# Broadcasting the first pre-norm gain by a four-row load and a Vector shuffle, with re-sized PE warm-up

A Trainium2 kernel in Tile, reviewed for correctness before it was run.

## The reference

~~~python
import jax, jax.numpy as jnp
from jax import lax
import numpy as np
D_MODEL = 1024
BATCH = 1
SEQ = 512
DEPTH = 1
MIX_WIDTH = D_MODEL
CONV_WIDTH = MIX_WIDTH // 2
CONV_GROUPS = 8
CONV_K = 3
MLSTM_HEADS = 4
MLSTM_V_DIM = (MIX_WIDTH - CONV_WIDTH) // MLSTM_HEADS
MLSTM_QK_DIM = MLSTM_V_DIM // 2
CHUNK = 128
D_FF = 2816
FFN_RESIDUAL_SCALE = 0.5
EPS = 1e-6
NEG_INF = -1e30
IN_SIZES = (CONV_WIDTH, CONV_WIDTH, CONV_WIDTH,
            MLSTM_HEADS * MLSTM_QK_DIM, MLSTM_HEADS * MLSTM_QK_DIM,
            MLSTM_HEADS * MLSTM_V_DIM, MLSTM_HEADS * MLSTM_V_DIM,
            2 * MLSTM_HEADS, 2 * MLSTM_HEADS)
W_IN_COLS = sum(IN_SIZES)
kernel_name = "hybrid_conv_mlstm_macaron_sandwich_encoder"
def rmsnorm(x, g):
    x32 = x.astype(jnp.float32)
    y = x32 * lax.rsqrt(jnp.mean(x32 * x32, axis=-1, keepdims=True) + EPS)
    return (y * g.astype(jnp.float32)).astype(x.dtype)
def swiglu(x, w_in, w_out):
    gate, up = jnp.split(x @ w_in, 2, axis=-1)
    return (jax.nn.silu(gate) * up) @ w_out
def mlstm_chunkwise(q, k, v, li, lf):
    B, H, S, DK = q.shape
    DV = v.shape[-1]
    NC = S // CHUNK
    q = q.reshape(B, H, NC, CHUNK, DK)
    k = k.reshape(B, H, NC, CHUNK, DK)
    v = v.reshape(B, H, NC, CHUNK, DV)
    li = li.reshape(B, H, NC, CHUNK)
    lf = lf.reshape(B, H, NC, CHUNK)
    b = jnp.cumsum(lf, axis=-1)
    g = b[..., -1]
    causal = jnp.tril(jnp.ones((CHUNK, CHUNK), dtype=bool))
    D = jnp.where(causal, b[..., :, None] - b[..., None, :] + li[..., None, :], NEG_INF)
    m_intra = jnp.max(D, axis=-1)
    w = g[..., None] - b + li
    m_chunk = jnp.max(w, axis=-1)
    e = jnp.exp(w - m_chunk[..., None])
    C_chunk = jnp.einsum('bhcl,bhclk,bhclv->bhckv', e, k, v)
    n_chunk = jnp.einsum('bhcl,bhclk->bhck', e, k)
    def step(carry, inp):
        C, n, m = carry
        g_c, Cc, nc, mc = inp
        m_new = jnp.maximum(g_c + m, mc)
        a = jnp.exp(g_c + m - m_new)
        s = jnp.exp(mc - m_new)
        C_new = a[..., None, None] * C + s[..., None, None] * Cc
        n_new = a[..., None] * n + s[..., None] * nc
        return (C_new, n_new, m_new), (C, n, m)
    init = (jnp.zeros((B, H, DK, DV), jnp.float32),
            jnp.zeros((B, H, DK), jnp.float32),
            jnp.full((B, H), NEG_INF, jnp.float32))
    xs = (jnp.moveaxis(g, 2, 0), jnp.moveaxis(C_chunk, 2, 0),
          jnp.moveaxis(n_chunk, 2, 0), jnp.moveaxis(m_chunk, 2, 0))
    _, (C_prev, n_prev, m_prev) = lax.scan(step, init, xs)
    C_prev = jnp.moveaxis(C_prev, 0, 2)
    n_prev = jnp.moveaxis(n_prev, 0, 2)
    m_prev = jnp.moveaxis(m_prev, 0, 2)
    m_inter = b + m_prev[..., None]
    m_t = jnp.maximum(m_inter, m_intra)
    P = jnp.exp(D - m_t[..., None]) * jnp.einsum('bhctk,bhcsk->bhcts', q, k)
    inter = jnp.exp(m_inter - m_t)
    numer = inter[..., None] * jnp.einsum('bhctk,bhckv->bhctv', q, C_prev) \
        + jnp.einsum('bhcts,bhcsv->bhctv', P, v)
    denom = inter * jnp.einsum('bhctk,bhck->bhct', q, n_prev) + jnp.sum(P, axis=-1)
    h = numer / jnp.maximum(jnp.abs(denom), jnp.exp(-m_t))[..., None]
    return h.reshape(B, H, S, DV)
def mixer(xn, w_in, conv_w, conv_b, gate_i_bias, gate_f_bias, head_gain, w_out):
    Bsz, S, _ = xn.shape
    H, DK, DV = MLSTM_HEADS, MLSTM_QK_DIM, MLSTM_V_DIM
    split_points = [int(p) for p in np.cumsum(IN_SIZES)[:-1]]
    bg, cg, hc, q, k, v, o, ig, fg = jnp.split(xn @ w_in, split_points, axis=-1)
    u = cg * hc
    u = lax.conv_general_dilated(u, conv_w[:, None, :].astype(u.dtype), window_strides=(1,),
                                 padding=[(1, 1)], dimension_numbers=('NWC', 'WIO', 'NWC'),
                                 feature_group_count=CONV_WIDTH)
    y_conv = bg * (u + conv_b.astype(u.dtype))
    def heads(t, d):
        return t.reshape(Bsz, S, H, d).transpose(0, 2, 1, 3).astype(jnp.float32)
    qh = heads(q, DK) * (DK ** -0.5)
    kh = heads(k, DK)
    vh = heads(v, DV)
    li = (ig.astype(jnp.float32) + gate_i_bias.astype(jnp.float32)).reshape(Bsz, S, 2, H).transpose(2, 0, 3, 1)
    lf = jax.nn.log_sigmoid(fg.astype(jnp.float32) + gate_f_bias.astype(jnp.float32)).reshape(Bsz, S, 2, H).transpose(2, 0, 3, 1)
    h_fwd = mlstm_chunkwise(qh, kh, vh, li[0], lf[0])
    flip = lambda t: jnp.flip(t, axis=2)
    h_bwd = flip(mlstm_chunkwise(flip(qh), flip(kh), flip(vh), flip(li[1]), flip(lf[1])))
    h = h_fwd + h_bwd
    h = h * lax.rsqrt(jnp.mean(h * h, axis=-1, keepdims=True) + EPS) \
        * head_gain.astype(jnp.float32).reshape(H, 1, DV)
    h = h.transpose(0, 2, 1, 3).reshape(Bsz, S, H * DV).astype(xn.dtype)
    y_mlstm = jax.nn.sigmoid(o) * h
    return jnp.concatenate([y_conv, y_mlstm], axis=-1) @ w_out
def setup_inputs(seed: int = 0) -> dict:
    key = jax.random.key(seed)
    ks = jax.random.split(key, 20)
    H = MLSTM_HEADS
    def nrm(k, shape, scale):
        return jax.random.normal(k, shape, jnp.float32) * scale
    def gain(k, n):
        return 1.0 + 0.05 * jax.random.normal(k, (DEPTH, n), jnp.float32)
    f_bias = jnp.tile(jnp.linspace(3.0, 6.0, H, dtype=jnp.float32), 2)[None, :] + nrm(ks[12], (DEPTH, 2 * H), 0.1)
    return {
        'x': jax.random.normal(ks[0], (BATCH, SEQ, D_MODEL), jnp.float32),
        'norm_ffn1_pre': gain(ks[1], D_MODEL),
        'norm_ffn1_post': gain(ks[2], D_MODEL),
        'w_ffn1_in': nrm(ks[3], (DEPTH, D_MODEL, 2 * D_FF), D_MODEL ** -0.5),
        'w_ffn1_out': nrm(ks[4], (DEPTH, D_FF, D_MODEL), D_FF ** -0.5),
        'norm_mix_pre': gain(ks[5], D_MODEL),
        'norm_mix_post': gain(ks[6], D_MODEL),
        'w_mix_in': nrm(ks[7], (DEPTH, D_MODEL, W_IN_COLS), D_MODEL ** -0.5),
        'conv_w': nrm(ks[8], (DEPTH, CONV_K, CONV_WIDTH), CONV_K ** -0.5),
        'conv_b': nrm(ks[9], (DEPTH, CONV_WIDTH), 0.02),
        'gate_i_bias': nrm(ks[10], (DEPTH, 2 * H), 0.1),
        'gate_f_bias': f_bias,
        'mlstm_norm': gain(ks[11], H * MLSTM_V_DIM),
        'w_mix_out': nrm(ks[13], (DEPTH, MIX_WIDTH, D_MODEL), MIX_WIDTH ** -0.5),
        'norm_ffn2_pre': gain(ks[14], D_MODEL),
        'norm_ffn2_post': gain(ks[15], D_MODEL),
        'w_ffn2_in': nrm(ks[16], (DEPTH, D_MODEL, 2 * D_FF), D_MODEL ** -0.5),
        'w_ffn2_out': nrm(ks[17], (DEPTH, D_FF, D_MODEL), D_FF ** -0.5),
    }
def reference(x, norm_ffn1_pre, norm_ffn1_post, w_ffn1_in, w_ffn1_out,
              norm_mix_pre, norm_mix_post, w_mix_in, conv_w, conv_b,
              gate_i_bias, gate_f_bias, mlstm_norm, w_mix_out,
              norm_ffn2_pre, norm_ffn2_post, w_ffn2_in, w_ffn2_out):
    for l in range(DEPTH):
        h = swiglu(rmsnorm(x, norm_ffn1_pre[l]), w_ffn1_in[l], w_ffn1_out[l])
        x = x + FFN_RESIDUAL_SCALE * rmsnorm(h, norm_ffn1_post[l])
        h = mixer(rmsnorm(x, norm_mix_pre[l]), w_mix_in[l], conv_w[l], conv_b[l],
                  gate_i_bias[l], gate_f_bias[l], mlstm_norm[l], w_mix_out[l])
        x = x + rmsnorm(h, norm_mix_post[l])
        h = swiglu(rmsnorm(x, norm_ffn2_pre[l]), w_ffn2_in[l], w_ffn2_out[l])
        x = x + FFN_RESIDUAL_SCALE * rmsnorm(h, norm_ffn2_post[l])
    return x
_drawn_inputs = setup_inputs
def setup_inputs(seed=0):
    import zlib
    import numpy as np
    out = dict(_drawn_inputs(seed))
    spreads = {}
    factors = {'conv_b': 4.499, 'gate_i_bias': 8.0, 'mlstm_norm': 3.206, 'norm_ffn2_post': 3.637}
    for name, (base, spread) in spreads.items():
        noise = np.random.default_rng([zlib.crc32(name.encode()), seed]).standard_normal(out[name].shape)
        drawn = base * np.exp(spread * noise) if base else spread * noise
        out[name] = __import__('jax').numpy.asarray(drawn.astype(out[name].dtype))
    for name, factor in factors.items():
        out[name] = (out[name] * factor).astype(out[name].dtype)
    return out
~~~

## The kernel before

This version passed the check below.

Parts that the change does not touch are left out, as marked.

~~~python
from contextlib import ExitStack
import concourse.bass as bass
import concourse.tile as tile
from concourse import mybir
from concourse.masks import make_identity
from concourse._compat import with_exitstack
F32 = mybir.dt.float32
F32R = mybir.dt.float32r
BF16 = mybir.dt.bfloat16
AF = mybir.ActivationFunctionType
ALU = mybir.AluOpType
AX = mybir.AxisListType
PSUM = bass.MemoryType.PSUM
P = 128
D = 1024
S = 512
NT = S // P
KD = D // P
DFF = 2816
NF = DFF // P
NH = 4
DK = 64
DV = 128
EPS = 1e-6
NEG = -1e30
SPLIT = ((8, 5), (8, 5))
WARM = 20
WARM2 = 4
ON_POOL = (0, 1, 2, 3)
PLAIN = 2
BW = 528
THIRD = tuple(n + f for f in (0, 22) for n in (3, 6, 9, 12, 15))
@with_exitstack
def encoder_kernel(ctx: ExitStack, tc: tile.TileContext, a: dict, out: bass.AP):
    nc = tc.nc
    const = ctx.enter_context(tc.tile_pool(name="const", bufs=1))
    xpool = ctx.enter_context(tc.tile_pool(name="xpool", bufs=NT))
    big = ctx.enter_context(tc.tile_pool(name="big", bufs=13))
    wpool = ctx.enter_context(tc.tile_pool(name="wpool", bufs=12))
    rawp = ctx.enter_context(tc.tile_pool(name="rawp", bufs=4))
    gbp = ctx.enter_context(tc.tile_pool(name="gbp", bufs=2))
    t4p = ctx.enter_context(tc.tile_pool(name="t4p", bufs=2))
    t2p = ctx.enter_context(tc.tile_pool(name="t2p", bufs=6))
    dramp = ctx.enter_context(tc.tile_pool(name="dramp", bufs=NT, space=bass.MemoryType.DRAM))
    small = ctx.enter_context(tc.tile_pool(name="small", bufs=4))
    psum = ctx.enter_context(tc.tile_pool(name="psum", bufs=8, space=PSUM))
    uid = [0]
    def nm(s):
        uid[0] += 1
        return f"{s}_{uid[0]}"
    def bigt(dt=F32):
        return big.tile([P, 4, BW], dt, tag="big", name=nm("big"))
    def ps():
        return psum.tile([P, 512], F32, tag="ps", name=nm("ps"))
    def t2(dt=F32):
        return t2p.tile([P, 512], dt, tag="t2", name=nm("t2"))
    def t4(dt=F32):
        return t4p.tile([P, 1024], dt, tag="t4", name=nm("t4"))
    def sm(shape, dt=F32, tag="sm"):
        return small.tile(shape, dt, tag=tag, name=nm(tag))
    def f32(ap):
        return ap.bitcast(F32)
    def blk(i, n=P):
        return slice(i * n, (i + 1) * n)
    def ch(v):
        return v.rearrange("p (c t) -> p c t", t=P)
    pinned = {"PE": True, "rest": True, "act": True}
    latest, mark = {}, {}
    def pin(ins):
        if pinned["PE" if ins.ins.engine == nc.tensor.engine else "rest"]:
            tc.keep_in_program_order(ins)
    w1i, w1o = a["w_ffn1_in"][0], a["w_ffn1_out"][0]
    wm, wo = a["w_mix_in"][0], a["w_mix_out"][0]
    w2i, w2o = a["w_ffn2_in"][0], a["w_ffn2_out"][0]
    BG, CG, HC, Q0, K0, V0, O0, GT = 0, 512, 1024, 1536, 1792, 2048, 2560, 3072
    MIXK = (0, 1, 2, 4, 5, 6, 7, 3)
    MIXT = [
# ... lines 78 to 128 left out
    def w_load(n):
        for _ in range(n):
            if pos[0] < len(stream):
# ... lines 132 to 134 left out
                if kk == "a":
                    top, low = aps
                    sums = rawp.tile([P, 1024], F32, tag="raw", name=nm("raw"))
                    nc.sync.dma_start(sums[:, 0:512], top[:, 0:512])
                    nc.sync.dma_start(sums[:, 512:1024], low[:, 512:1024])
                    nc.gpsimd.dma_start(
                        sums.rearrange("p (g f) -> p g f", g=2),
                        top[:, 512:1024].rearrange("p (g f) -> p g f", g=1).broadcast_to([P, 2, 512]), accum_op=ALU.add)
                    if ring:
                        own = ring.pop(0)
                        ring.append(own)
                    else:
# ... lines 147 to 149 left out
                        own = own2.pop(0)
                    nc.sync.dma_start(own, top[:, 0:512])
                    raws = [own, sums]
                    if ahead_own:
                        oh, ol = (wpool.tile([P, 1024], F32R, tag="w", name=nm(v)) for v in ("whi", "wlo"))
# ... lines 155 to 158 left out
                if kk == "b":
                    nc.gpsimd.dma_start(kept[0], aps[0][:, 0:512], accum_op=ALU.add)
                    aps = [aps[0]]
                    own = [kept.pop(0)]
# ... lines 163 to 168 left out
                for ap in aps:
                    raw = t4() if third else rawp.tile([P, 1024], F32, tag="raw", name=nm("raw"))
                    if isinstance(kk, str):
                        nc.sync.dma_start(raw[:, 1024 - ap.shape[1]:], ap)
                    else:
                        nc.sync.dma_start(raw if kk == 1 else raw.rearrange("p (k f) -> p k f", k=kk), ap)
                    raws.append(raw)
                raws += own
                loaded.append((raws, kk))
    def w_pair(g, u):
        def wt(n):
            return wpool.tile([P, 1024], F32R, tag="w", name=nm(n))
# ... lines 181 to 206 left out
    def w_out_a(r0, r1, ah=None, al=None):
        c = (slice(0, 512), slice(512, 1024))
        def wt(n):
            return wpool.tile([P, 1024], F32R, tag="w", name=nm(n))
        t = keep()
        if ah is None:
            ah, al = wt("whi"), wt("wlo")
            split(ah[:, c[0]], al[:, c[0]], r0)
        pin(nc.vector.tensor_tensor(out=t, in0=r0, in1=r1[:, c[1]], op=ALU.add))
        kept.append(t)
        split(ah[:, c[1]], al[:, c[1]], t)
# ... lines 218 to 221 left out
    def w_out_b(r1, t4_):
        c = (slice(0, 512), slice(512, 1024))
        hi, lo, t = (wpool.tile([P, 1024], F32R, tag="w", name=nm(n)) for n in ("whi", "wlo", "wt"))
        split(hi, lo, r1)
        split(t[:, c[0]], t[:, c[1]], t4_)
        return {2: (hi[:, c[0]], lo[:, c[0]]), 3: (hi[:, c[1]], lo[:, c[1]]), 4: (t[:, c[0]], t[:, c[1]])}
    def w_split(n):
        for _ in range(n):
            if not loaded:
                w_load(1)
            if not loaded:
                return
            raws, kk = loaded.pop(0)
            if isinstance(kk, str):
                ready.append((w_out_a if kk == "a" else w_out_b)(*raws))
                continue
            if len(raws) == 2:
                ready.append(w_pair(*raws))
                continue
            raw = raws[0]
            hi = wpool.tile([P, 1024], F32R, tag="w", name=nm("whi"))
            lo = wpool.tile([P, 1024], F32R, tag="w", name=nm("wlo"))
            eng = nc.gpsimd if done[0] in ON_POOL else nc.vector
            done[0] += 1
            split(hi, lo, raw, eng)
            if kk > 1:
                hi, lo = (v.rearrange("p (k f) -> p k f", k=kk) for v in (hi, lo))
            ready.append((hi, lo))
    def w_get(ahead=2):
        w_split(max(0, 1 + ahead - len(ready)))
        return ready.pop(0)
    def xtile():
        return xpool.tile([P, D], F32, tag="x", name=nm("x"))
    x_t = [xtile() for _ in range(NT)]
    x_d = [dramp.tile([P, D], F32, tag="xd", name=nm("xd")) for _ in range(NT)]
    def x_load(tb, parts=1):
        for i in range(parts):
            h = blk(i, D // parts)
            nc.sync.dma_start(x_t[tb][:, h], a["x"][0, blk(tb), h])
    def queued(out, in_):
        tc.keep_in_program_order(nc.sync.dma_start(out, in_))
    def gain(name):
        g = gbp.tile([P, D], F32, tag="gb", name=nm("gb"))
        queued(g, a[name].broadcast_to([P, D]))
        return g
    g_row = gbp.tile([P, D], F32, tag="gb", name="g_row")
    nc.sync.dma_start(g_row[0:1, :], a["norm_ffn1_pre"])
    x_load(0, 2)
    x_load(1, 2)
    w_load(2)
    x_load(2)
    w_load(1)
    x_load(3)
    w_load(1)
    ident = const.tile([P, P], F32, name="ident")
    make_identity(nc, ident)
    nhalf = const.tile([P, 4], F32, name="nhalf")
    nc.gpsimd.memset(nhalf, -0.5)
    rawg = const.tile([P, KD, 16], F32, name="rawg")
    warm = rawg.rearrange("p k f -> p (k f)").bitcast(BF16)
    nc.gpsimd.memset(warm, 0.0)
    vrows = const.tile([20, P], F32, name="vrows")
    ones = vrows[0:1, :]
    nc.gpsimd.memset(ones, 1.0)
    pw = ps()
    first = [ps() for _ in range(4)]
    g_pre = [ps() for _ in range(2)]
    for n in range(WARM):
        pin(nc.tensor.matmul(pw[:, 0:256], warm[:, 0:P], warm, start=True, stop=True))
        if n == 11:
            for i in range(2):
                pin(nc.tensor.matmul(g_pre[i], ones, g_row[0:1, blk(i, 512)], start=True, stop=True))
    def split(hi, lo, src, eng=nc.vector):
        latest["hi"] = nc.scalar.copy(out=hi, in_=src)
        if pinned["act"]:
            pin(latest["hi"])
        latest["lo"] = eng.tensor_tensor(out=lo, in0=src, in1=f32(hi), op=ALU.subtract)
        pin(latest["lo"])
    def split_free(hi, lo, src):
        nc.scalar.copy(out=hi, in_=src)
        nc.vector.tensor_tensor(out=lo, in0=src, in1=f32(hi), op=ALU.subtract)
    def rstd(parts, n, mul, tag="rs"):
        w = parts[0].shape[1]
        acc = None
        for p_ in parts:
            t = sm([P, 4], tag=tag)
            if acc is None:
                pin(nc.vector.tensor_scalar(
                    out=t[:, 0:w], in0=p_, scalar1=mul / n, scalar2=mul * EPS, op0=ALU.mult, op1=ALU.add))
            else:
                pin(nc.vector.scalar_tensor_tensor(
                    out=t[:, 0:w], in0=p_, scalar=mul / n, in1=acc, op0=ALU.mult, op1=ALU.add))
            acc = t[:, 0:w]
        r = sm([P, 4], tag=tag)
        latest["pow"] = nc.gpsimd.tensor_tensor(out=r[:, 0:w], in0=acc, in1=nhalf[:, 0:w], op=ALU.pow)
        return r[:, 0:w]
    junk = const.tile([P, 512], BF16, name="junk")
    def sumsq(src):
        s = sm([P, 1], tag="ss")
        pin(nc.scalar.activation(junk[:, 0:src.shape[1]], src, AF.Square, accum_out=s))
        return s
    def new_xq():
        return {"q": {}, "f": {}}
    def xq_tile(xq, key):
        if key not in xq["q"]:
            xq["q"][key] = bigt(F32R)
        return xq["q"][key]
    def xq_hl(xq, key):
        if "m" in xq and isinstance(key, tuple):
            return tuple(xq_tile(xq, (key[0], v))[:, :, blk(key[1], 256)] for v in "hl")
        t = xq_tile(xq, key)
        return t[:, :, 0:256], t[:, :, 256:512]
    def flip_q(tb, xs, xq, halves=(0, 1), bank=None):
        full = []
        for b in halves:
            pt = bank or ps()
            for k in range(4):
                pin(nc.tensor.transpose(out=pt[:, blk(k)], in_=xs[:, blk(4 * b + k)], identity=ident))
            hi, lo = xq_hl(xq, (b, tb // 2))
            split(hi[:, :, blk(tb % 2)], lo[:, :, blk(tb % 2)], ch(pt))
            if b not in xq["f"]:
                xq["f"][b] = bigt()
            if bank:
                return lambda: pin(nc.vector.tensor_copy(xq["f"][b][:, :, blk(tb)], ch(pt)))
            full.append((b, pt))
        for b, pt in full:
            pin(nc.scalar.copy(xq["f"][b][:, :, blk(tb)], ch(pt)))
    def combine_x(xq):
        f = xq["f"]
# ... lines 351 to 369 left out
    def pre_norm(tb, g, parts=2):
        xs = t4()
        r = rstd([sumsq(x_t[tb][:, blk(i, D // parts)]) for i in range(parts)], D, 1.0)
        for i in range(2):
            h = blk(i, 512)
            gh = g[i] if isinstance(g, list) else g[:, h]
            pin(nc.vector.scalar_tensor_tensor(
                out=xs[:, h], in0=x_t[tb][:, h], scalar=r, in1=gh, op0=ALU.mult, op1=ALU.mult))
        return xs
    def flip_m(tb, xs, xq):
        for b in range(2):
            pt = ps()
            for k in range(4):
                nc.tensor.transpose(out=pt[:, blk(k)], in_=xs[:, blk(4 * b + k)], identity=ident)
            key = (b, tb // 2)
            hi, lo = xq_hl(xq, key)
            split(hi[:, :, blk(tb % 2)], lo[:, :, blk(tb % 2)], ch(pt))
            if key not in xq["f"]:
                v = xtile() if tb // 2 else rawp.tile([P, 1024], F32, tag="raw", name=nm("raw"))
# ... lines 389 to 403 left out
    FULL = slice(0, 512)
    def mm_cols(o, w, xq):
        n = 0
        for ww, xx in ((0, "h"), (0, "l"), (1, "h")):
            for k in range(KD):
                nc.tensor.matmul(
                    o, w[ww][:, k, :], xq_tile(xq, (k // 4, xx))[:, k % 4, FULL], start=n == 0, stop=n == 3 * KD - 1)
                n += 1
    def mm_part(o, w, x, first):
        hi, lo = w
        n = 0
        for ww, xx in ((hi, 0), (hi, 1), (lo, 0)):
            for k in range(4):
                pin(nc.tensor.matmul(
                    o, ww[:, k, :], x[xx][:, k, :], start=first and n == 0, stop=n == 11, skip_group_check=True))
                n += 1
    def ffn(xq, between, finish, mid=None, within=None, ahead=(2, 2, 1, 1), late=None, prep=None, block=0):
# ... lines 421 to 428 left out
        def plain(o, w, th, hooks=None, i=None):
            hi, lo = w
            n = 0
            for ww, xx in ((hi, 0), (hi, 1), (lo, 0)):
                if hooks and (i, n // KD) in hooks:
                    hooks[i, n // KD]()
                for k in range(KD):
                    pin(nc.tensor.matmul(
                        o, ww[:, k, :], xq_hl(xq, (k // 4, th))[xx][:, k % 4, :], start=n == 0, stop=n == 3 * KD - 1))
                    n += 1
        ws, pts = [], []
        for i in range(2 * PLAIN):
            ws.append(w_get(ahead[i]))
            pts.append(ps())
            plain(pts[i][:, 0:256], ws[i], 0, between, i)
        pinned["rest"] = False
# ... lines 445 to 462 left out
        for j in range(PLAIN, NF):
# ... lines 464 to 466 left out
            if j == NF - 1:
                ahead_own.append(True)
                w_load(2)
                ahead_own.clear()
            x, y, z = ps(), ps(), ps()
            a_, u, c = t2(), t2(), t2()
            product(1, w, x, True)
            pinned["PE"] = False
            nc.scalar.copy(a_[:, h0], x[:, h0])
            product(5, w, y, True)
            nc.scalar.copy(u[:, h0], y[:, h0])
            if pending:
# ... lines 479 to 482 left out
            nc.vector.tensor_tensor(out=c[:, h1], in0=y[:, h0], in1=a_[:, h1], op=ALU.add)
            product(2, w, z, True)
            mark["dve"] = nc.vector.tensor_tensor(out=c[:, h0], in0=z[:, h0], in1=a_[:, h0], op=ALU.add)
            mark["act"] = nc.scalar.activation(c, c, AF.Silu)
# ... lines 487 to 534 left out
        def product_out(n, left, right, first, last_):
            tb, half = bank[n]
            for t in range(2):
# ... lines 538 to 540 left out
                for x, y in ((0, 0), (0, 1), (1, 0)):
                    nc.tensor.matmul(
                        acc[tb + t][half], left[n][x][:, blk(t)], right[n][y], start=first and x == y == 0,
                        stop=last_ and x == 1, skip_group_check=True)
        def taken(n):
            for t in range(2):
# ... lines 547 to 550 left out
                elif n == 5:
                    tt(e22, o, e21, ALU.subtract, lambda v: (pin(v), mark.update(taken=v)))
                elif n == 6:
                    tt(e12, o, e12, ALU.subtract, pin)
                else:
                    tt(e21, o, e12, ALU.subtract, pin)
        def mm_out(tb, half, k, hT, w):
            fresh = (tb, half) not in begun
            begun.add((tb, half))
            for hh, ww in ((0, 0), (0, 1), (1, 0)):
                nc.tensor.matmul(
                    acc[tb][half], hT[hh][:, blk(tb)], w[ww][:, blk(half, 512)],
                    start=fresh and hh == ww == 0, stop=k == NF - 1 and hh == 1, skip_group_check=True)
        pinned["rest"], pinned["act"] = True, False
        lefts = left_a(0)
        with tc.issue_after(mark["act"].ins), tc.issue_after(mark["dve"].ins):
            w_split(2)
        got = {at: ps() for at in ((2, 0), (3, 0))}
        acc = [[None] * 2 for _ in range(NT)]
        for t in (2, 3):
            acc[t][0] = got[t, 0]
        product_out(1, lefts[0], ready[0], True, False)
        last(*pending)
        for at in ((2, 1), (3, 1), (0, 1), (1, 1), (0, 0), (1, 0)):
            acc[at[0]][at[1]] = ps()
        hs, plain_n = None, 0
        ks = {}
# ... lines 578 to 590 left out
                        mm_out(tb, half, n, *ks[n])
            elif kind == "a":
                if n % 2 == 0 and n:
                    lefts = left_a(n)
                left, right = lefts[n % 2], w_get(1)
                for m in ((1, 6, 7, 5) if n else (6, 7, 5)):
                    product_out(m, left, right, n == 0, n == seven - 1)
                    if n == seven - 1:
                        taken(m)
            else:
                if n % 2 == 0:
                    with tc.issue_after(mark["taken"].ins):
                        lefts = left_b(n)
                left, right = lefts[n % 2], w_get(2)
                for m in (2, 3, 4):
                    product_out(m, left, right, False, False)
        ring.clear()
        pinned["rest"] = False
        def whole(tb):
            o = []
            for half in range(2):
                v = acc[tb][half]
                if (tb, half) in extra:
                    tt(extra[tb, half], v, extra[tb, half], ALU.add)
                    v = extra[tb, half]
                o.append(v)
            return o
        if prep:
            prep()
        for tb in range(NT):
            todo = [(half, k) for half in ((1, 0) if tb == NT - 1 else (0, 1)) for k in range(NF - tail, NF)]
            if tb == NT - 1 and mid:
                todo.sort(key=lambda v: v[1])
            for n, (half, k) in enumerate(todo):
                if n == 4 and within:
                    within(tb)
                mm_out(tb, half, k, *ks[k])
            finish(tb, whole(tb))
    xT1 = new_xq()
    xs = [pre_norm(tb, g_pre) for tb in range(2)]
    full = []
    for tb in range(2):
        for b in range(2):
            full.append(flip_q(tb, xs[tb], xT1, (b,), first[2 * tb + b]))
        if tb == 0:
            for i in range(WARM2):
                pin(nc.tensor.transpose(out=pw[:, 0:P], in_=xs[0][:, blk(i % 4)], identity=ident))
        w_split(1)
    for fn in full:
        fn()
    st1 = {}
    def rest1(tb):
        st1[tb] = pre_norm(tb, g_pre)
    def rows8(rows, base):
        v = ident[0:rows, base:base + 64].rearrange("p (d x) -> p d x", d=2)
        return v[:, :, 0:4]
    selc = const.tile([P, 8], F32, name="selc")
    nc.vector.tensor_tensor(
        out=selc.rearrange("p (d h) -> p d h", d=2), in0=rows8(P, 0), in1=rows8(P, 64), op=ALU.add,
    )
    selp = const.tile([P, 8, DK], F32R, name="selp")
    nc.vector.tensor_copy(selp, selc.broadcast_to([P, 8, DK]))
    pm = const.tile([36, 4], F32, name="pm")
    nc.vector.tensor_reduce(
        out=pm, in_=selc[0:36].rearrange("p (d h) -> p h d", d=2), axis=AX.X, op=ALU.add,
    )
    par = const.tile([36, 2], F32, name="par")
    nc.vector.tensor_reduce(
        out=par, in_=selc[0:36].rearrange("p (d h) -> p d h", d=2), axis=AX.X, op=ALU.add,
    )
    gbias = const.tile([P, 1], F32, name="gbias")
    nc.gpsimd.memset(gbias, 0.0)
    def late1():
        queued(vrows[0:12], a["conv_w"][0].rearrange("k (c p) -> (k c) p", p=P))
        queued(vrows[12:16], a["conv_b"][0].rearrange("(c p) -> c p", p=P))
        queued(vrows[16:20], a["mlstm_norm"][0].rearrange("(c p) -> c p", p=P))
        for i, (nme, d) in enumerate((("gate_i_bias", 0), ("gate_i_bias", 1), ("gate_f_bias", 0), ("gate_f_bias", 1))):
            queued(gbias[32 * i:32 * i + 4, :], a[nme][0, 4 * d:4 * d + 4].rearrange("(p o) -> p o", o=1))
        st["g_post"] = gain("norm_ffn1_post")
    def wgates():
        queued(rawg, wm[:, GT:GT + 16].rearrange("(k p) f -> p k f", p=P))
    wv = []
    def v_split():
        for i in range(4):
            if not loaded:
                w_load(1)
            (raw,), _ = loaded.pop(0)
            bt = bigt(F32R).rearrange("p q f -> p (q f)")
            hi, lo = (bt[:, blk(n, 2 * BW)].rearrange("p (k f) -> p k f", k=2) for n in range(2))
            split(hi[:, :, 0:512], lo[:, :, 0:512], raw.rearrange("p (k f) -> p k f", k=2))
            rg = rawg[:, 2 * i:2 * i + 2, :]
            nc.gpsimd.tensor_copy(out=hi[:, :, 512:BW], in_=rg)
            nc.gpsimd.tensor_tensor(out=lo[:, :, 512:BW], in0=rg, in1=f32(hi[:, :, 512:BW]), op=ALU.subtract)
            wv.append((hi, lo))
    st = {}
    def finish1(tb, acc):
        if tb == 0:
            st["g"] = gain("norm_mix_pre")
            st["xq"] = {"q": {}, "f": {}, "m": True}
            st["acc"] = {}
        st["acc"][tb] = acc
        for b in {0: (0,), 1: (1,), 2: (2,), 3: (3,)}[tb]:
            post_norm(b, st["acc"][b], st["g_post"], 4.0)
            st[b] = pre_norm(b, st["g"])
            nc.gpsimd.dma_start(x_d[b], x_t[b])
    def within1(tb):
        if tb >= 2:
# ... lines 698 to 709 left out
    vv = vaug.rearrange("p c (h e) -> p c h e", e=BW // 4)
    nc.gpsimd.memset(vv[:, :, :, DV:DV + 1], 1.0)
    spread = t2()
    nc.gpsimd.memset(spread, 0.0)
    spread_v = spread.rearrange("p (t q h) -> p t q h", t=NT, h=32)
    for tb in range(NT):
        pv_ = [ps(), ps()]
        n = 0
        for k in range(KD):
# ... lines 719 to 721 left out
            for xx, ww in ((0, hi), (0, lo), (1, hi)):
                for i, at in enumerate((slice(0, 256), slice(256, BW))):
                    nc.tensor.matmul(
                        pv_[i][:, 0:at.stop - at.start], xv(xx, k, tb), ww[:, k % 2, at],
                        start=n == 0, stop=n == 3 * KD - 1)
# ... lines 727 to 729 left out
        nc.scalar.copy(spread_v[:, tb, :, 0:4], pv_[1][:, 256:272].rearrange("p (q h) -> p q h", h=4))
    pg = ps()
    for tb in range(NT):
        nc.tensor.transpose(out=pg[:, blk(tb)], in_=spread[:, blk(tb)], identity=ident)
    mark.update(latest)
    with tc.issue_after(mark["lo"].ins), tc.issue_after(mark["hi"].ins):
        w_split(2)
    with tc.issue_after(mark["pow"].ins):
        RA, RB = bigt(), bigt()
        nc.gpsimd.memset(RA[0:36, 0:2], 0.0)
        I, F = RA[0:36, 0, 0:512], RA[0:36, 1, 0:512]
        T1, T2 = RA[0:36, 2, 0:512], RA[0:36, 3, 0:512]
        B, A = RB[0:36, 0, 0:512], RB[0:36, 1, 0:512]
        CM, U = RB[0:36, 2, 0:512], RB[0:36, 3, 0:512]
        nc.gpsimd.memset(U, 1.0)
        nc.gpsimd.memset(ch(U)[:, :, 0:1], 0.0)
        HLT = bigt(F32R)
        UHL, IHL = HLT[:, 0, 0:512], HLT[:, 1, 0:512]
        nc.gpsimd.memset(f32(HLT[:, 0:2]), 0.0)
        sel = HLT.rearrange("p q f -> p (q f)")[:, 2 * BW:2 * BW + 8 * P].rearrange("p (j m) -> p j m", m=P)
        QT = bigt()
        Q1, Q2 = QT[:, 0, 0:512], QT[0:36, 1, 0:512]
        nc.gpsimd.memset(QT[:, 0:2], 0.0)
        parl = QT[0:36, 2, 0:2 * DK]
        nc.gpsimd.tensor_copy(parl.rearrange("p (e x) -> p e x", x=DK), par.broadcast_to([36, 2, DK]))
        gm = const.tile([36, 4, 8], F32, name="gm")
        amax, gsum, mprev, aco = gm[:, 0, 0:4], gm[:, 1, 0:4], gm[:, 2, :], gm[:, 3, 0:4]
# ... lines 757 to 762 left out
    def chain1():
# ... lines 764 to 776 left out
        nc.vector.tensor_tensor(out=F, in0=F, in1=T2, op=ALU.add)
        nc.gpsimd.memset(T1, 0.0)
        nc.gpsimd.memset(ch(T1)[:, :, 0:1], NEG)
    def chain2():
        nc.vector.tensor_tensor_scan(out=B, data0=U, data1=F, initial=0.0, op0=ALU.mult, op1=ALU.add)
# ... lines 782 to 789 left out
        nc.scalar.activation(aco, aco, AF.Exp)
    m4 = mprev[:, 0:4].broadcast_to([36, 4, P])
    def chain3():
        nc.vector.tensor_tensor(out=T2, in0=B, in1=U, op=ALU.add)
        nc.vector.tensor_tensor(out=ch(T1), in0=m4, in1=ch(U), op=ALU.subtract)
        nc.scalar.activation(T1, T1, AF.Exp)
        nc.vector.tensor_tensor(out=ch(CM), in0=ch(A), in1=gsum.broadcast_to([36, 4, P]), op=ALU.add)
        def f_u(p0, r):
            s_ = slice(p0, p0 + 4)
# ... lines 799 to 806 left out
    def chain4():
# ... lines 808 to 813 left out
        nc.vector.tensor_tensor(
            out=acd, in0=aco.rearrange("p (o c) -> p o c", o=1).broadcast_to([36, 4, 4]),
            in1=pm.broadcast_to([36, 4, 4]), op=ALU.mult,
        )
        nc.vector.tensor_copy(sel, selc.broadcast_to([P, 8, P]))
    acd = const.tile([36, 4, 4], F32, name="acd")
    h0, h1 = slice(0, 256), slice(256, 512)
    RIGHT = {1: (0, 0), 2: (1, 0), 3: (1, 1), 4: "t4", 5: "t1", 6: "t2", 7: "t3"}
    def col():
        pt = ps()
        mm_cols(pt, w_get(), xq)
        return pt
    def seven(top, low, scale=None, done=None):
        w = w_get(1)
        x, yz = ps(), ps()
        x, y, z = x[:, h0], yz[:, h0], yz[:, h1]
        a_, u = t2(), low
# ... lines 831 to 837 left out
        def plus(o, v, s):
            if scale is None:
                nc.vector.tensor_tensor(out=o, in0=v, in1=s, op=ALU.add)
            else:
                nc.vector.scalar_tensor_tensor(out=o, in0=v, scalar=scale, in1=s, op0=ALU.mult, op1=ALU.add)
        product(1, x, True)
        copy(a_[:, h0], x)
        product(5, y, True)
        copy(u[:, h0], y)
        product(6, x, False)
        copy(a_[:, h1], x)
        product(3, y, False)
        product(2, z, True)
        plus(top[:, h1], y, a_[:, h1])
        plus(top[:, h0], z, a_[:, h0])
# ... lines 853 to 859 left out
        else:
            copy(low[:, h0], x)
    pv = ps()
    nc.tensor.transpose(out=pv[:, 0:20], in_=vrows, identity=ident[0:20, 0:20])
    vec = const.tile([P, 20], F32, name="vec")
    nc.vector.tensor_copy(vec, pv[:, 0:20])
# ... lines 866 to 913 left out
    def weigh_k():
        for c in range(NT):
            for d in range(2):
                i = c if d == 0 else 3 - c
                if i < 3:
                    nc.vector.tensor_tensor(
                        out=kp[:, d, i],
                        in0=pkn[c // 2][:, blk(c % 2, 256)].rearrange("p (h e) -> p h e", e=DK),
                        in1=nat2[:, c, 32 * d:32 * d + 4].broadcast_to([P, NH, DK]), op=ALU.mult,
                    )
    qt_pair = {}
    def weigh_q():
        for pr in range(2):
            qt = gbp.tile([P, D], F32, tag="gb", name=nm("qt"))
            for d in range(2):
                pi = ps()
                nc.tensor.matmul(
                    pi, selp[:, 4 * d + 2 * pr:4 * d + 2 * pr + 2, :].rearrange("p a b -> p (a b)"), IHL,
                    start=True, stop=True,
                )
                for e in range(2):
# ... lines 935 to 962 left out
    plain_o(1)
    pkn = [ps(), ps()]
    for c in range(NT):
        for pr in range(2):
            nc.tensor.transpose(
                out=pkn[c // 2][:, blk(2 * (c % 2) + pr)], in_=kk_[:, pr, blk(c)], identity=ident,
            )
    pn1, pn2 = ps(), ps()
    pn2v = pn2[:, 0:256].rearrange("p (c r) -> p c r", r=64)
    for c in range(NT):
        nc.tensor.transpose(out=pn1[:, blk(c)], in_=Q1[:, blk(c)], identity=ident)
    for c in range(NT):
        nc.tensor.transpose(out=pn2v[:, c, 0:36], in_=Q2[:, blk(c)], identity=ident[0:36, 0:36])
    nc.tensor.matmul(
        pn2[:, 256:272], parl, acd.rearrange("p q c -> p (q c)"),
        start=True, stop=True,
    )
    Ct = bigt()
# ... lines 981 to 984 left out
    nat2 = const.tile([P, NT, 36], F32, name="nat2")
    nc.scalar.copy(nat2, pn2v[:, :, 0:36])
    acb = const.tile([P, 4, 4], F32, name="acb")
# ... lines 988 to 996 left out
    def states():
        for h in range(NH):
            pc = ps()
            for i in range(3):
                for d in range(2):
                    c = i if d == 0 else 3 - i
                    nc.tensor.matmul(
                        pc[d * DK:(d + 1) * DK, i * 129:(i + 1) * 129], kp[:, d, i, h, :], vv[:, c, h, 0:DV + 1],
                        start=True, stop=True,
                    )
            nc.scalar.copy(Cs[:, h, 0, :], pc[:, 0:129])
# ... lines 1008 to 1013 left out
    def head_a(h):
        pr, e = h // 2, h % 2
        if e == 0:
            both = [ps(), ps()]
            for c in range(NT):
                for o in range(2):
                    os_ = slice(o * DK, (o + 1) * DK)
                    nc.tensor.matmul(both[o][:, blk(c)], kk_[os_, pr, blk(c)], qq[os_, pr, blk(c)], start=True, stop=True)
            scores[h], scores[h + 1] = both
        pS = scores.pop(h)
        E = t4()
        for d in range(2):
            row = 32 * d + h
            pE = ps()
            nc.tensor.matmul(pE, sel[:, 4 * d + h, :], UHL, start=True, stop=True)
            for c in range(NT):
                nc.scalar.activation(
# ... lines 1031 to 1033 left out
            sgn = 1 if d == 0 else -1
            nc.gpsimd.affine_select(
                out=ch(E[:, blk(d, 512)]), in_=ch(E[:, blk(d, 512)]), compare_op=ALU.is_ge, fill=0.0, base=0,
                pattern=[[0, NT], [sgn, P]], channel_multiplier=-sgn,
# ... lines 1038 to 1040 left out
    def head_b(h):
        pr, e = h // 2, h % 2
        E = hs[h]
        hsum = t2()
        bank, dest, before = {}, {}, {}
        for d in range(2):
            bank[d] = [ps(), ps()]
            dest[d] = [bank[d][c // 2][:, (c % 2) * 256:(c % 2) * 256 + 129] for c in range(NT)]
            before[d] = [c - 1 if d == 0 else 2 - c for c in range(NT)]
            for c in range(NT):
                nc.tensor.matmul(
                    dest[d][c], E[:, d * 512 + c * P:d * 512 + (c + 1) * P], vv[:, c, h, 0:DV + 1],
                    start=c % 2 == 0, stop=before[d][c] < 0, skip_group_check=True,
                )
        for n in range(NT - 1):
            for d in range(2):
                c = [c for c in range(NT) if before[d][c] >= 0][n]
                ds = slice(d * DK, (d + 1) * DK)
                nc.tensor.matmul(
                    dest[d][c], qt_pair[pr][ds, e * 512 + c * P:e * 512 + (c + 1) * P], Cs[ds, h, before[d][c], :],
                    start=False, stop=True, skip_group_check=True,
                )
        for d in range(2):
# ... lines 1064 to 1070 left out
            for g in range(2):
                pov, den = po_[g], dens[:, 2 * g:2 * g + 2]
                if d == 0:
                    nc.vector.tensor_tensor(
                        out=ch(hsum[:, blk(g, 256)]), in0=pov[:, :, 0:DV], in1=den.broadcast_to([P, 2, DV]), op=ALU.mult,
                    )
                else:
# ... lines 1078 to 1085 left out
        r = rstd([ssq], DV, 1.0, tag="den4")
        nc.vector.tensor_tensor(out=ch(hsum), in0=ch(hsum), in1=r.broadcast_to([P, NT, DV]), op=ALU.mult)
        hs[h] = hsum
    def head_c(h):
        pT = ps()
        for c in range(NT):
            nc.tensor.transpose(out=pT[:, blk(c)], in_=hs[h][:, blk(c)], identity=ident)
        y = t2()
        nc.vector.scalar_tensor_tensor(
# ... lines 1095 to 1120 left out
    for n, k in enumerate(MIXK):
        if n < 5:
            wmo[k] = w_get(0)
        else:
            raw = rawp.tile([P, 1024], F32, tag="raw", name=nm("raw"))
            nc.sync.dma_start(raw, wo[blk(k), :])
            bt = bigt(F32R).rearrange("p q f -> p (q f)")
            split(bt[:, 0:1024], bt[:, 1024:2048], raw)
            wmo[k] = (bt[:, 0:1024], bt[:, 1024:2048])
    for tb in range(NT):
        x_t[tb] = xtile()
        nc.gpsimd.dma_start(x_t[tb], x_d[tb])
    g_post2 = gain("norm_mix_post")
    g_pre3 = gain("norm_ffn2_pre")
    xT3 = new_xq()
    xs = {}
    for tb in range(NT):
        acc = [ps(), ps()]
        for half in range(2):
            for n, k in enumerate(MIXK):
                if half and tb and n == 6:
                    flip_q(tb - 1, xs[tb - 1], xT3)
                yy = yc if k < 4 else ym
                for yi, wi in ((0, 0), (0, 1), (1, 0)):
                    nc.tensor.matmul(
                        acc[half], yy[yi][:, k % 4, blk(tb)], wmo[k][wi][:, blk(half, 512)],
                        start=(n == 0 and yi == 0 and wi == 0), stop=(n == 7 and yi == 1),
                    )
        post_norm(tb, acc, g_post2, 1.0)
        xs[tb] = pre_norm(tb, g_pre3)
    g_post3 = gain("norm_ffn2_post")
    def store(tb, h):
        nc.sync.dma_start(out[0, blk(tb), h], x_t[tb][:, h])
    ffn(xT3, {(3, 2): lambda: flip_q(3, xs[3], xT3)}, lambda tb, acc: post_norm(tb, acc, g_post3, 4.0, store, (1, 0) if tb == NT - 1 else (0, 1)), block=1)
_INS = [
    "x", "norm_ffn1_pre", "norm_ffn1_post", "w_ffn1_in", "w_ffn1_out", "norm_mix_pre", "norm_mix_post",
# ... lines 1157 to 1159 left out
def kernel(**inputs):
# ... lines 1161 to 1167 left out
    for name in _INS:
        a = _np.ascontiguousarray(inputs[name])
        arrays[f"in_{name}_dram"] = a
        args[name] = nc.dram_tensor(
            f"in_{name}_dram", a.shape, _mybir.dt.from_np(a.dtype), kind="ExternalInput"
        ).ap()
    out = nc.dram_tensor("out_0_dram", (1, S, D), F32, kind="ExternalOutput").ap()
# ... lines 1175 to 1179 left out
~~~

## The change

The first RMSNorm gain is needed on all 128 partitions as early as possible. It used to be one row, spread by two fp32 matmuls against a row of ones into two PSUM banks. Now a small DMA puts the row on partitions 0, 32, 64 and 96, and an in-place Vector `stream_shuffle` copies each quadrant's first partition to the other 31. That takes the slow fp32 matmuls off the PE and frees two PSUM banks. The warm-up becomes a helper that issues bf16 matmuls, with `WARM` and `WARM2` raised to fill the freed time.

~~~diff
--- before.py
+++ after.py
@@ -23,10 +23,10 @@
 DV = 128
 EPS = 1e-6
 NEG = -1e30
 SPLIT = ((8, 5), (8, 5))
-WARM = 20
-WARM2 = 4
+WARM = 28
+WARM2 = 6
 ON_POOL = (0, 1, 2, 3)
 PLAIN = 2
 BW = 528
 THIRD = tuple(n + f for f in (0, 22) for n in (3, 6, 9, 12, 15))
@@ -264,9 +264,9 @@
         g = gbp.tile([P, D], F32, tag="gb", name=nm("gb"))
         queued(g, a[name].broadcast_to([P, D]))
         return g
     g_row = gbp.tile([P, D], F32, tag="gb", name="g_row")
-    nc.sync.dma_start(g_row[0:1, :], a["norm_ffn1_pre"])
+    nc.sync.dma_start(g_row[0:P:32, :], a["norm_ffn1_pre"].broadcast_to([4, D]))
     x_load(0, 2)
     x_load(1, 2)
     w_load(2)
     x_load(2)
@@ -280,18 +280,16 @@
     rawg = const.tile([P, KD, 16], F32, name="rawg")
     warm = rawg.rearrange("p k f -> p (k f)").bitcast(BF16)
     nc.gpsimd.memset(warm, 0.0)
     vrows = const.tile([20, P], F32, name="vrows")
-    ones = vrows[0:1, :]
-    nc.gpsimd.memset(ones, 1.0)
     pw = ps()
     first = [ps() for _ in range(4)]
-    g_pre = [ps() for _ in range(2)]
-    for n in range(WARM):
-        pin(nc.tensor.matmul(pw[:, 0:256], warm[:, 0:P], warm, start=True, stop=True))
-        if n == 11:
-            for i in range(2):
-                pin(nc.tensor.matmul(g_pre[i], ones, g_row[0:1, blk(i, 512)], start=True, stop=True))
+    pin(nc.vector.stream_shuffle(out=g_row, in_=g_row, mask=[0] * 32))
+    g_pre = g_row
+    def warming(n):
+        for _ in range(n):
+            pin(nc.tensor.matmul(pw[:, 0:256], warm[:, 0:P], warm, start=True, stop=True))
+    warming(WARM)
     def split(hi, lo, src, eng=nc.vector):
         latest["hi"] = nc.scalar.copy(out=hi, in_=src)
         if pinned["act"]:
             pin(latest["hi"])
@@ -632,10 +630,9 @@
     for tb in range(2):
         for b in range(2):
             full.append(flip_q(tb, xs[tb], xT1, (b,), first[2 * tb + b]))
         if tb == 0:
-            for i in range(WARM2):
-                pin(nc.tensor.transpose(out=pw[:, 0:P], in_=xs[0][:, blk(i % 4)], identity=ident))
+            warming(WARM2)
         w_split(1)
     for fn in full:
         fn()
     st1 = {}
~~~

## The check

The check is the build for the chip, then a run in the instruction-level simulator with its race detector on. The run must end, and the outputs must be finite and agree with the reference within bounds. The ways it can end:

A. it passes
B. a data race: two accesses to the same memory (SBUF, PSUM or DRAM) that nothing orders, a PSUM bank conflict among them
C. a semaphore race: a wait that different increments can meet, or an increment or clear that is not ordered with a wait and can change what the wait sees
D. deadlock or hang: instructions wait on each other for ever, whether the build finds the cycle, the simulator stops, or the run times out
E. NaN or inf turns up in an output or on the way
F. wrong values: finite, but they differ from the reference by more than the check allows
G. a read of memory that was never written or still holds another tile's data, or an access out of bounds
H. the build refuses the kernel: no space, an operand or instruction that the hardware rules do not allow, or a check of the builder such as low-precision accumulation
I. the chip stops the program with an error

## The review, before the run

**Least trusted place: the shuffle's input.** The DMA into `g_row[0:P:32, :]` writes 4 of 128 partitions. Then `stream_shuffle(out=g_row, in_=g_row, mask=[0] * 32)` names all 128 as input, so 124 partitions are read before anything wrote them.
- `g_row` is the first tile of tag "gb", so no earlier tile owns those bytes. They hold the simulator's NaN fill, not stale data.
- With mask 0 everywhere, output partition 32q+i takes partition 32q for q = 0..3 and every i. All four sources were loaded, so all 128 output rows are finite and no NaN is selected.
- The result is clean if only selected or written values are judged. A finiteness or initialisation test on the whole input operand would stop here. No line, such as a memset of `g_row`, closes this.

**In-place shuffle.** Input and output are the same access pattern with the same dtype. The permutation acts across lanes at one free offset, and partition 32q maps to itself. A later column never depends on an overwritten earlier one.

**DMA shapes.** The source is `a["norm_ffn1_pre"].broadcast_to([4, D])` from a (1, 1024) array, the same form `gain` uses with 128. The destination is 4 × 1024 with the 32-partition step in dim 0. The Trainium skill's DMA page faults partition steps only in later dims. The rule that dim 0 steps one row is for compute operands, and the shuffle uses the full contiguous tile.

**Ordering on `g_row`.** DMA to shuffle is a tracked write-then-read on overlapping bytes, and so is shuffle to `pre_norm`. The shuffle is pinned ahead of the pinned norm work on Vector and waits only on the first sync DMA, so there is no cycle.

**Consumers.** `pre_norm` has `g[i] if isinstance(g, list) else g[:, h]`, so a tile works as well as the old list. `rest1` passes the same `g_pre`. Both tensor inputs of `scalar_tensor_tensor` are now in SBUF and start at partition 0, so the two-input quadrant hazard does not arise.

**"gb" slots (bufs=2).** `g_row` now lives until the last `rest1` instead of dying at the matmuls. The second tile, `norm_ffn1_post` in `late1`, takes the other slot. The third, `norm_mix_pre` in `finish1(0)`, needs `g_row` released. Its last readers are the first-FFN pre-norms, which do not depend on the `norm_mix_pre` load or on the sync DMAs queued after it. There is no slot deadlock.

**PSUM.** The opening demand falls from 1 + 4 + 2 = 7 banks to 1 + 4 = 5 of 8. `pw` is written by 28 and then 6 matmuls, each `start=True, stop=True`, and nothing reads it. Its last write comes before the FFN's `pts` tiles. Fewer live banks cannot create a new wait.

**Warm-up operand.** `warm` aliases `rawg`: 8 × 16 fp32 = 128 words = 256 bf16 columns. It is fully zeroed, so `warm[:, 0:P]` and the 256-column moving operand are in range. The later `wgates` DMA and `v_split` reads follow `warming(WARM2)` in program order, and Tile tracks the write-after-read.

**`vrows`.** Removing `ones` drops the memset on row 0. `late1` loads rows 0:12, 12:16 and 16:20, so the later 20-row transpose reads only written data. No visible use of `ones` remains.

**Numerics.** An exact fp32 copy replaces a multiplication by 1.0 on the PE. The gain itself cannot get worse.

**Semaphores.** All are generated by Tile; the change adds no manual increment or wait.

Remaining risk is the unselected NaN input, then a builder objection to the strided DMA or the in-place shuffle. The notes describe never-written memory as NaN-filled, which bites through values, and no NaN value reaches an output here.

A 63%, B 2%, C 1%, D 3%, E 11%, F 3%, G 11%, H 5%, I 1%

Forecast: A

## The result

The version read memory that it had not written, or went out of bounds.

~~~text
RuntimeError: Attempt to read data for sbuf tensor g_row_95 (id: 10) accessed memory that's partially uninitialized
~~~

## The repair

A later version passed the same check. Against the failing version:

~~~diff
--- before.py
+++ after.py
@@ -259,37 +259,40 @@
             h = blk(i, D // parts)
             nc.sync.dma_start(x_t[tb][:, h], a["x"][0, blk(tb), h])
     def queued(out, in_):
         tc.keep_in_program_order(nc.sync.dma_start(out, in_))
     def gain(name):
         g = gbp.tile([P, D], F32, tag="gb", name=nm("gb"))
         queued(g, a[name].broadcast_to([P, D]))
         return g
     g_row = gbp.tile([P, D], F32, tag="gb", name="g_row")
-    nc.sync.dma_start(g_row[0:P:32, :], a["norm_ffn1_pre"].broadcast_to([4, D]))
+    for i in range(2):
+        nc.vector.memset(g_row[:, blk(i, 512)], 0.0)
+        nc.scalar.dma_start(g_row[0:P:32, blk(i, 512)], a["norm_ffn1_pre"][:, blk(i, 512)].broadcast_to([4, 512]))
     x_load(0, 2)
     x_load(1, 2)
     w_load(2)
     x_load(2)
     w_load(1)
     x_load(3)
     w_load(1)
     ident = const.tile([P, P], F32, name="ident")
     make_identity(nc, ident)
     nhalf = const.tile([P, 4], F32, name="nhalf")
     nc.gpsimd.memset(nhalf, -0.5)
     rawg = const.tile([P, KD, 16], F32, name="rawg")
     warm = rawg.rearrange("p k f -> p (k f)").bitcast(BF16)
     nc.gpsimd.memset(warm, 0.0)
     vrows = const.tile([20, P], F32, name="vrows")
     pw = ps()
     first = [ps() for _ in range(4)]
-    pin(nc.vector.stream_shuffle(out=g_row, in_=g_row, mask=[0] * 32))
+    for i in range(2):
+        pin(nc.vector.stream_shuffle(out=g_row[:, blk(i, 512)], in_=g_row[:, blk(i, 512)], mask=[0] * 32))
     g_pre = g_row
     def warming(n):
         for _ in range(n):
             pin(nc.tensor.matmul(pw[:, 0:256], warm[:, 0:P], warm, start=True, stop=True))
     warming(WARM)
     def split(hi, lo, src, eng=nc.vector):
         latest["hi"] = nc.scalar.copy(out=hi, in_=src)
         if pinned["act"]:
             pin(latest["hi"])
~~~

## Which parts matter

Each of these was run through the same check:

- only the part of the repair at lines 268 to 268 (from `nc.sync.dma_start(g_row[0:P:32, :], a["norm_ffn1_pre"].broadcast_to([4`) of the failing version: passed the check
- only the part of the repair at lines 286 to 286 (from `pin(nc.vector.stream_shuffle(out=g_row, in_=g_row, mask=[0] * 32))`) of the failing version: read memory that it had not written, or went out of bounds, as before

## Why

**The fault.** Two lines together cause it. The load `nc.sync.dma_start(g_row[0:P:32, :], a["norm_ffn1_pre"].broadcast_to([4, D]))` writes partitions 0, 32, 64 and 96 of `g_row`. Then `pin(nc.vector.stream_shuffle(out=g_row, in_=g_row, mask=[0] * 32))` names the whole tile as its input.

The tile is `[P, D]` in F32, which is 128 × 1024 × 4 = 524288 bytes. The load fills 4 × 1024 × 4 = 16384 of them, one part in 32. The other 124 partitions have no writer before the shuffle, and `g_row` is the first tile of tag "gb", so nothing earlier was written through that slot.

The message names `g_row_95` and says the read met memory that is "partially uninitialized". It does not name the reading instruction. The code leaves only one candidate: the shuffle is the first reader of `g_row`. The next readers, in `pre_norm`, come after the shuffle has written all 128 partitions.

The run shows that the simulator judges the operand the shuffle declares, not the lanes its mask selects. That all four selected partitions were loaded did not help.

The version before read exactly what it had loaded. It wrote `g_row[0:1, :]` and the matmul took `g_row[0:1, blk(i, 512)]`. The change widened the read from one loaded row to 128 rows and the load only to four.

**The repair.** The part at line 268 alone passed the check. That part holds three things: the `nc.vector.memset(g_row[:, blk(i, 512)], 0.0)`, the split of the load into two halves, and the move of the load from the sync queue to the scalar queue. These were not run separately.

By the code, only the memset can matter for this message. The two half loads still write the same four partitions, `g_row[0:P:32, blk(i, 512)]`, and the issuing engine does not change which bytes are written. The memsets cover all 128 partitions of both halves. Each load follows the memset of its half in program order, and Tile orders the overlapping writes, so the gain lands on top of the zeros.

The split of the shuffle into two halves, run alone, failed as before. Each half still reads 124 unwritten partitions. It has nothing to do with the fault.

The smallest repair the evidence supports is one `nc.vector.memset(g_row, 0.0)` before the original load on the sync queue, not run.

**Cure or silence.** The memset makes every byte of the operand defined, so it removes the reported condition itself. The values used afterwards do not appear to depend on the zeros. If the shuffle had carried them through, the gain would be zero on 124 partitions and the first FFN's normed input zero there, yet the version with the memset agreed with the reference.

`WARM`, `WARM2`, the `warming` helper and the removal of `ones` are left alone by the repair and play no part.

**Not settled.** No run separates the memset from the queue move and the split load.

## On a chip

Probably only the checker objects: with `mask=[0] * 32` the leftover bytes on the 124 unwritten partitions are read and then dropped, and the loaded gain replaces them. This rests on the code's mask, on the Trainium skill's page "VectorE: DVE Perf Modes", which describes the shuffle hardware as a 32-way permute, and on the repaired version passing in the simulator with zeros there; no chip run is shown.

## The review in hindsight

The review found the exact place and counted it right: "124 partitions are read before anything wrote them." It also wrote that "No line, such as a memset of `g_row`, closes this." It then gave G 11% and forecast A.

The step that went wrong is "The notes describe never-written memory as NaN-filled, which bites through values, and no NaN value reaches an output here." That assumed, without a check, that the simulator looks only at values that arrive somewhere. It does not; the shuffle's read is tested on the operand as declared. The review had named that alternative itself, "A finiteness or initialisation test on the whole input operand would stop here", and closed it with no line of code.

The code offered a warning. Elsewhere it clears before a partial write: `nc.gpsimd.memset(gbias, 0.0)` precedes loads of four rows at every 32nd partition, and `nc.gpsimd.memset(spread, 0.0)` precedes a copy into four of each 32 columns. The new partial load of `g_row` has no such clear, although the next instruction names the whole tile as input. The old version's matmul also read only the row that was loaded.

The remaining points, on slots, PSUM banks and `vrows`, agree with the repaired version, which keeps those lines and passes.

## What to carry to other kernels

When a full-tile copy or matmul broadcast is replaced by a sparse load plus a shuffle, compare the bytes written with the whole input operand of the next instruction, not with the lanes its mask selects. In this simulator a `stream_shuffle`'s declared read of partly unwritten SBUF stops the run even if the unwritten lanes are discarded. Clear the tile before the sparse load; cutting the reading instruction into pieces does not help if each piece still spans the unwritten partitions.
